# A change to a kernel

A Trainium2 kernel in Tile. Each change is traced through the code before it is run; then its result is given, and at the end why.

## The inputs

From the reference program:

~~~python
D_MODEL = 1024
BATCH = 1
SEQ = 2048
DEPTH = 1
GRID_W = 64
CTX_LEN = 256
HG_DIM = 128
HG_WIDTH = D_MODEL // 2
HG_HEADS = HG_WIDTH // HG_DIM
MLP_WIDTH = D_MODEL - HG_WIDTH
MLP_HEADS = 4
MLP_DIM = MLP_WIDTH // MLP_HEADS
MLP_CHUNK = 128
SCAN_CHUNK = 32
MIX_WIDTH = HG_WIDTH + MLP_WIDTH
PROJ_WIDTH = 5 * HG_WIDTH + 2 * MLP_WIDTH
D_FF = 2816
CONV_W = 3
EPS = 1e-6
kernel_name = "hybrid_hgrn2_gmlp_dit_prefix"
_drawn_inputs = setup_inputs
def setup_inputs(seed: int = 0) -> dict:
    key = jax.random.key(seed)
    ks = jax.random.split(key, 22)
    nrm = jax.random.normal
    L, D, F = DEPTH, D_MODEL, D_FF
    return {
        "x": nrm(ks[0], (BATCH, SEQ, D), jnp.float32),
        "c": nrm(ks[1], (BATCH, D), jnp.float32),
        "ctx": nrm(ks[2], (BATCH, CTX_LEN, D), jnp.float32),
        "c_ctx": nrm(ks[3], (D,), jnp.float32),
        "w_ada": nrm(ks[4], (L, D, 6 * D), jnp.float32) * (0.5 * D ** -0.5),
        "b_ada": nrm(ks[5], (L, 6 * D), jnp.float32) * 0.02,
        "norm_mix": 1.0 + 0.1 * nrm(ks[6], (L, D), jnp.float32),
        "norm_ffn": 1.0 + 0.1 * nrm(ks[7], (L, D), jnp.float32),
        "w_in": nrm(ks[8], (L, D, PROJ_WIDTH), jnp.float32) * D ** -0.5,
        "lb_logits_fwd": nrm(ks[9], (L, HG_WIDTH), jnp.float32),
        "lb_logits_bwd": nrm(ks[10], (L, HG_WIDTH), jnp.float32),
        "hg_norm": 1.0 + 0.1 * nrm(ks[11], (L, HG_WIDTH), jnp.float32),
        "sgu_norm_g": 1.0 + 0.1 * nrm(ks[12], (L, MLP_WIDTH), jnp.float32),
        "sgu_norm_b": 0.02 * nrm(ks[13], (L, MLP_WIDTH), jnp.float32),
        "w_spatial": nrm(ks[14], (L, MLP_HEADS, MLP_CHUNK, MLP_CHUNK), jnp.float32) * MLP_CHUNK ** -0.5,
        "b_spatial": 1.0 + 0.1 * nrm(ks[15], (L, MLP_HEADS, MLP_CHUNK), jnp.float32),
        "w_out": nrm(ks[16], (L, MIX_WIDTH, D), jnp.float32) * MIX_WIDTH ** -0.5,
        "w_up": nrm(ks[17], (L, D, 2 * F), jnp.float32) * D ** -0.5,
        "conv_w": nrm(ks[18], (L, CONV_W, CONV_W, F), jnp.float32) / CONV_W,
        "conv_b": 0.02 * nrm(ks[19], (L, F), jnp.float32),
        "w_down": nrm(ks[20], (L, F, D), jnp.float32) * F ** -0.5,
        "norm_final": 1.0 + 0.1 * nrm(ks[21], (D,), jnp.float32),
    }
def setup_inputs(seed=0):
    import zlib
    import numpy as np
    out = dict(_drawn_inputs(seed))
    spreads = {}
    factors = {'ctx': 200.0,
     'c_ctx': 123.725,
     'hg_norm': 3.737,
     'sgu_norm_g': 3.804,
     'sgu_norm_b': 25.181,
     'b_spatial': 3.641,
     'conv_b': 8.0}
    for name, (base, spread) in spreads.items():
        noise = np.random.default_rng([zlib.crc32(name.encode()), seed]).standard_normal(out[name].shape)
        drawn = base * np.exp(spread * noise) if base else spread * noise
        out[name] = __import__('jax').numpy.asarray(drawn.astype(out[name].dtype))
    for name, factor in factors.items():
        out[name] = (out[name] * factor).astype(out[name].dtype)
    return out
~~~

## The kernel

This version passes the check below. Parts that the changes do not touch are left out, as marked.

~~~python
from contextlib import ExitStack
import numpy as np
import concourse.bass as bass
from concourse import mybir
from concourse.masks import make_identity
from concourse._compat import with_exitstack
F32 = mybir.dt.float32
F32R = mybir.dt.float32r
BF16 = mybir.dt.bfloat16
U8 = mybir.dt.uint8
AF = mybir.ActivationFunctionType
ALU = mybir.AluOpType
PSUM = bass.MemoryType.PSUM
DRAM = bass.MemoryType.DRAM
P = 128
D = 1024
NK = D // P
SEQ = 2048
TH = SEQ // 2
NCH = TH // P
CTX = 256
HW = 512
NH = 4
# ... lines 24 to 29 left out
SB = 32
NB_ = LV.index(SB)
AL = 512
# ... lines 33 to 39 left out
    m.append(np.eye(P, dtype=bool))
    return np.ascontiguousarray(np.stack(m, 1).reshape(P, 8 * P).astype(np.float32))
def view(t, off, dims):
    return bass.AP(t.tensor, t.offset + off, [list(t.ap[0])] + [list(d) for d in dims])
# ... lines 44 to 59 left out
def tile_trunk(ctx, tc, x, c, cx, c_ctx, w_ada, b_ada, norm_mix, norm_ffn, w_in, hg_norm, sgu_g, sgu_b,
# ... lines 61 to 63 left out
    ld = nc.sync.dma_start
    st = nc.sync.dma_start
    pin = tc.keep_in_program_order
    x = x[0]
    w_ada, w_in, w_out, w_up, w_down = w_ada[0], w_in[0], w_out[0], w_up[0], w_down[0]
    cst = ctx.enter_context(tc.tile_pool(name="cst", bufs=1))
    dr = ctx.enter_context(tc.tile_pool(name="dr", bufs=1, space=DRAM))
# ... lines 71 to 91 left out
    def rstd(pool, ss, n, scale, bias=EPS, keep=lambda i: i):
        r = pool.tile([P, 8], F32, tag="rs", name="rs", bufs=2)
        keep(G.tensor_scalar(out=r[:, :n], in0=ss, scalar1=scale, scalar2=bias, op0=ALU.mult, op1=ALU.add))
# ... lines 95 to 97 left out
    def split(hi, lo, raw, eng=None, keep=lambda i: i):
        keep(S.copy(hi, raw))
        (eng or G).tensor_sub(lo, raw, hi.bitcast(F32))
# ... lines 101 to 107 left out
        def add(self, g):
            self.tasks.append(g)
# ... lines 110 to 135 left out
    hg_q, df_q, bg_q = Pump(), Pump(), Pump()
    def slot():
        hg_q.slot()
        df_q.slot()
        bg_q.slot()
    es1, esh, esk, esw = ExitStack(), ExitStack(), ExitStack(), ExitStack()
    with es1:
# ... lines 143 to 145 left out
        pk = esk.enter_context(tc.tile_pool(name="pk", bufs=1, side="right", reuse_waits="tile"))
        ph = esh.enter_context(tc.tile_pool(name="ph", bufs=1, side="right", reuse_waits="tile"))
        wa = [p1.tile([P, NK, TH], F32, tag=t, name="wa", align_bytes=AL) for t in ("xl", "xh")]
        wsT = pm.tile([P, NH, P], F32, name="wsT")
        rh = pm.tile([P, NH, P], F32, name="rh")
        msk = pm.tile([P, NB_, SB], U8, name="msk")
        hf = [pm.tile([P, P], F32, name=f"hf{h}") for h in range(NH)]
        hb = [pm.tile([P, P], F32, name=f"hb{h}") for h in range(NH)]
        tb0 = [pm.tile([P, NCH], F32, name=f"tb0_{h}") for h in range(NH)]
        def bank(tag):
            return ps.tile([P, 512], F32, tag=tag, name=tag, bufs={"pj": 3, "sc": 2, "mi": 3}[tag])
        raws, turn = {"w": [0, 1, 2], "b": [1, 2]}, {"w": 0, "b": 0}
        def raw_tile(use="b"):
            turn[use] += 1
            return p1.tile([P, D], F32, tag=f"raw{raws[use][(turn[use] - 1) % len(raws[use])]}", name="raw")
        w_raw, w_free = {}, [0, 1]
        def load_raw(key):
            raw = raw_tile("w").rearrange("p (k c) -> p k c", c=P)
            ld(raw, w_in[:, key[0]:key[0] + P].rearrange("(k p) c -> p k c", p=P))
            w_raw[key] = raw
        w_late = []
        def split_w(key, late=False):
            if key not in w_raw:
                load_raw(key)
            raw, at = w_raw[key], w_free.pop(0)
            hi = p1.tile([P, NK, P], F32R, tag=f"whi{at}", name="whi", align_bytes=AL)
            lo = p1.tile([P, NK, P], F32R, tag=f"wlo{at}", name="wlo", align_bytes=AL)
            S.copy(hi, raw)
            def low():
                i = V.tensor_sub(lo, raw, hi.bitcast(F32))
                if late:
                    pin(i)
                del w_raw[key]
            w_late.append(low)
            if not late:
                split_low()
            return hi, lo, at
# ... lines 183 to 185 left out
        def put(dst, src, wait=2.5):
            hg_q.later(lambda: pin(st(dst, src)), wait)
        def x_sums():
            return pm.tile([P, 8], F32, tag="xss", name="xss", bufs=2)
        def x_square(xs, ss, i0=0, keep=pin):
            for i, xt in enumerate(xs):
                jk = pm.tile([P, D], BF16, tag="acc", name="xjk")
                keep(S.activation(jk, xt, AF.Square, accum_out=ss[:, i0 + i:i0 + i + 1]))
        def x_scale(xs, ss, keep=pin):
            r = rstd(pm, ss[:, :len(xs)], len(xs), 1.0 / D, keep=keep)
            for i, xt in enumerate(xs):
                keep(V.tensor_scalar(out=xt, in0=xt, scalar1=r[:, i:i + 1], scalar2=None, op0=ALU.mult))
# ... lines 198 to 203 left out
        def x_mod(pt, k, hi, lo, n, eng):
            fl = pm.tile([P, 512], F32, tag="sig", name="xfl", bufs=2)
            modulate(fl[:, :n], pt, 0, k, eng)
            split(hi, lo, fl[:, :n], V)
# ... lines 208 to 210 left out
        ld(cc[:, 0, :], c[0].rearrange("(p k) -> p k", k=8))
        ld(cc[:, 1, :], c_ctx.rearrange("(p k) -> p k", k=8))
        sg = pm.tile([P, 2, 8], F32, name="sg")
        wv = w_ada.rearrange("(p k) e -> p k e", k=8)
        wts, pa, nxt = {}, {}, {}
        pct = [bank("mi"), bank("mi"), bank("mi"), bank("sc")]
        xc = [raw_tile() for i in range(2)]
        acc = ph.tile([P, 2, 512], F32, tag="S", name="acc")
        cw = ph.tile([P, 8 * SB + 34], F32, tag="qs", name="cw")
# ... lines 220 to 222 left out
        def load_ada(g, qs=(0, 1)):
            for q in (qs,) if isinstance(qs, int) else qs:
                t = wa[g // 2][:, 4 * (g % 2) + 2 * q:4 * (g % 2) + 2 * q + 2, :]
                wts[g, q] = t.rearrange("p a (b e) -> p (a b) e", e=512)
                ld(wts[g, q], wv[:, 4 * q:4 * q + 4, g * 512:(g + 1) * 512])
# ... lines 228 to 236 left out
        def ada_columns(g):
# ... lines 238 to 241 left out
            cols = view(pv, 0, [[1, 2], [2, 4]])
            if g < 2:
                V.tensor_add(s1[:, :, sl], cols, view(bcol, 4 * g, [[0, 2], [1, 4]]))
            else:
                V.tensor_mul(a1[:, :, sl], cols, view(nmix, 4 * (g % 2), [[0, 2], [1, 4]]))
                V.tensor_add(a1[:, :, sl], a1[:, :, sl], view(nb, 4 * (g % 2), [[0, 2], [1, 4]]))
# ... lines 248 to 251 left out
        chl = pk.tile([P, NK, CTX], F32R, tag="F", name="ch", align_bytes=AL)
        cll = ph.tile([P, NK, CTX], F32R, tag="Q", name="cl", align_bytes=AL)
        def ctx_mods(k0):
            fls = [pm.tile([P, 512], F32, tag="sig", name="xfl", bufs=2) for i in range(2)]
            def part(i, n, eng):
                modulate(fls[i][:, n * CTX:(n + 1) * CTX], pct[k0 // 2 + i][:, n * CTX:(n + 1) * CTX], 1, k0 + 2 * i + n, eng)
            def hi(i):
                S.copy(chl[:, k0 + 2 * i:k0 + 2 * i + 2, :], fls[i].rearrange("p (k c) -> p k c", c=CTX))
            def lo(i):
                k = slice(k0 + 2 * i, k0 + 2 * i + 2)
                V.tensor_sub(cll[:, k, :], fls[i].rearrange("p (k c) -> p k c", c=CTX), chl[:, k, :].bitcast(F32))
# ... lines 263 to 270 left out
        def key_tile(tag, shape=(P, TH), dtype=F32, name="K"):
            return pk.tile(list(shape), dtype, tag=tag, name=name, bufs=3 if tag == "M" else 2, align_bytes=AL)
        xg = [ph.tile([P, D], F32, tag="vt", name="xg", bufs=2) for i in range(2)]
        xg += [ph.tile([P, D], F32, tag="sgt", name="xg"), key_tile("R", name="xg")]
        x_rows = [x[i * P:(i + 1) * P, :] for i in range(2 * NCH)]
        with tc.manual_schedule():
            load_ada(2)
            for i in range(2):
                ld(xc[i], cx[0][i * P:(i + 1) * P, :])
# ... lines 280 to 285 left out
            load_raw((0, CTX))
            load_ada(1)
            load_raw((HW, CTX))
# ... lines 289 to 302 left out
            ss = x_sums()
            x_square(xc, ss, keep=lambda i: i)
            x_scale(xc, ss, keep=lambda i: i)
            ada_products(0, 0)
            for k in range(NK):
                for i in range(2):
                    o = (k % 2) * 256 + i * P
                    T.transpose(pct[k // 2][:, o:o + P], xc[i][:, k * P:(k + 1) * P], ident)
            ada_products(0, 1)
            ada_copy(0)
            ada_columns(0)
            ada_products(3, 0)
            load_raw((2 * HW, CTX))
            for i in range(4):
                ld(xg[i], x_rows[i])
            ctx_mods(0)
            ada_products(3, 1)
            ada_copy(3)
            nxt[0, CTX] = split_w((0, CTX))
            ada_products(1, 0)
            ada_columns(3)
            opened[0, 0] = bank("pj")
            w_products(opened[0, 0][:, :CTX], nxt[0, CTX], chl, cll, slice(0, CTX), 0, 4)
            nxt[HW, CTX] = split_w((HW, CTX))
            ada_products(1, 1)
# ... lines 328 to 333 stand in the diff
            for k in range(NK):
                pt = bank("mi")
                for i in range(4):
                    pin(T.transpose(pt[:, i * P:(i + 1) * P], xs[i][:, k * P:(k + 1) * P], ident))
                sl = slice(g0 * P, g0 * P + 512)
                x_mod(pt, k, xh[:, k, sl], xl[:, k, sl], 512, S if k % 2 else V)
                if k % 2:
                    yield 1.6
# ... lines 342 to 355 stand in the diff
                if i == 3:
                    x_scale(xs, ss2)
                yield w
# ... lines 359 to 364 stand in the diff
            n = 0
            for g in range(0, NCH, 2):
                for i in range(2):
                    ld(xs[i], x_rows[NCH + g + i])
                yield 6.0
                ss = x_sums()
                x_square(xs, ss)
                x_scale(xs, ss)
                yield 6.0
                for k in range(0, NK, 2):
                    pt = bank("mi")
                    for kk in range(2):
                        for i in range(2):
                            o = kk * 256 + i * P
                            pin(T.transpose(pt[:, o:o + P], xs[i][:, (k + kk) * P:(k + kk + 1) * P], ident))
                    sp = sps[n % 2]
                    n += 1
                    for kk in range(2):
                        sl = slice(kk * 256, kk * 256 + 256)
                        x_mod(pt[:, sl], k + kk, sp[:, 0, sl], sp[:, 1, sl], 256, S)
                    for t, d in ((0, xh_d), (1, xl_d)):
                        st(d[:, k:k + 2, g * P:g * P + 256], sp[:, t, :].bitcast(F32).rearrange("p (k c) -> p k c", k=2))
                    yield 2.2
        def misc():
            mf = pm.tile([P, NB_, SB], F32, tag="gu", name="mf", bufs=2)
            for i in range(0, P, SB):
                ld(mf[i:i + SB], masks.rearrange("p (l j) -> p l j", j=P)[i:i + SB, :NB_, i:i + SB])
            V.tensor_copy(msk, mf)
            yield 1.0
            wsr = pm.tile([P, NH, P], F32, tag="nt", name="wsr", bufs=2)
            ld(wsr, w_sp[0].rearrange("h p q -> p h q"))
            bsb = pm.tile([P, NH, P], F32, tag="nt", name="bsb", bufs=2)
            ld(bsb, b_sp[0:1].broadcast_to([P, NH, P]))
            yield 5.0
            pv = bank("mi")
            for h in range(NH):
                T.transpose(pv[:, h * P:(h + 1) * P], wsr[:, h, :], ident)
            V.tensor_copy(wsT, pv.rearrange("p (h q) -> p h q", q=P))
            yield 2.5
            pv = bank("mi")
            for h in range(NH):
                T.matmul(pv[:, h * P:(h + 1) * P], ones, wsT[:, h, :], start=True, stop=True)
            for h in range(NH):
                V.scalar_tensor_tensor(out=rh[:, h, :], in0=pv[:, h * P:(h + 1) * P], scalar=sgb[:, h:h + 1],
                                       in1=bsb[:, h, :], op0=ALU.mult, op1=ALU.add)
            yield 0.0
        def conv_taps():
            cw = conv_w[0].rearrange("a b (f p) -> (a b f) p", p=P)
            for i in range(2):
                tr = raw_tile()[:99, :P]
                ld(tr, cw[i * 99:(i + 1) * 99, :])
# ... lines 416 to 419 left out
        def level_update(arr, W, B, tot, kk):
            n = W // (2 * B)
            nb = W // B
            o = view(arr, 0, [[2 * B, n], [W + B, 2], [1, B]])
            if kk:
                t = view(tot, nb + 1, [[2, n], [-(nb + 1), 2], [0, B]])
            else:
                t = view(tot, 1, [[2, n], [nb - 1, 2], [0, B]])
            V.tensor_mul(o, o, t)
        def next_tot(tot, W, B):
            nb = W // B
            od = B in (1, 4, 16, 64)
            t2 = ph.tile([P, 2 * (W // (2 if od else 4))], F32, tag=f"T{int(od)}", name="tot")
            t2 = t2[:, :nb].rearrange("p (d n) -> p d n", d=2)
            pin(V.tensor_mul(t2, tot[:, :, 0::2], tot[:, :, 1::2]))
            return t2
        def run_banks(banks, peek=None):
            keys = [(b[0], b[2]) for b in banks]
            tail = [(peek, 512)] if peek is not None else []
            for i, (col, n0, n, sink, pre) in enumerate(banks):
                if pre is not None:
                    pre()
                up = list(dict.fromkeys(keys[i:] + tail))
# ... lines 443 to 449 stand in the diff
                hiT, loT = (chl, cll) if n == CTX else (xh, xl)
                sl = slice(n0, n0 + n)
                k0 = 4 if (i, n0) in opened else 0
                pj = opened.pop((i, n0)) if k0 else bank("pj")
                for k in range(k0, NK):
                    if k and n == 512:
                        slot()
                        if k == 3:
                            split_low()
                        if k == 6 and len(up) > 2 and up[2] not in nxt and not w_raw:
                            load_raw(up[2])
                    w_products(pj[:, :n], (hi, lo), hiT, loT, sl, k, k + 1)
                sink()(n0, n, pj[:, :n])
                slot()
                if keys[i] not in keys[i + 1:]:
                    w_free.append(nxt.pop(keys[i])[2])
        def tile_banks(col, sink, W=TH, pre=None):
            return [(col, n0, min(512, W), sink, pre if n0 == 0 else None) for n0 in range(0, W, 512)]
        def sink_gate(F, K, d_t, d_k):
            def f(n0, n, pj):
                S.activation(F[:, d_t, n0:n0 + n], pj, AF.Sigmoid)
                S.activation(K[:, d_k, n0:n0 + n], pj, AF.Sigmoid, scale=-1.0)
            return f
        def sink_gate_x(F, KS, d):
            def f(n0, n, pj):
                S.activation(F[:, 1 - d, n0:n0 + n], pj, AF.Sigmoid)
                for h in range(2):
                    S.activation(view(KS[(d + h) % 2], n0 + h, [[2, n // 2]]), view(pj, h, [[2, n // 2]]), AF.Sigmoid,
                                 scale=-1.0)
            return f
        def level_keys(M, R, B, tot):
            nb = TH // B
            M2 = key_tile("M")
            if B == P // 2:
                n = TH // (2 * B)
                keep_, over = (0, [[2 * B, n], [1, B]]), (B, [[2 * B, n], [1, B]])
                S.copy(view(M2, *over), view(R, *over))
                for dst, at, o in ((M2, keep_, nb + 1), (R, over, 0)):
                    V.tensor_mul(view(dst, *at), view(M, *at), view(tot, o, [[2, n], [0, B]]))
                return M2
            n = TH // (4 * B)
            pin(S.copy(view(M2, B, [[4 * B, n], [1, 2 * B]]), view(R, B, [[4 * B, n], [1, 2 * B]])))
            for dst, off, step, o, o2 in ((M2, 0, 3 * B, nb + 1, 1 - nb), (R, B, B, 0, nb + 3)):
                at = (off, [[4 * B, n], [step, 2], [1, B]])
                V.tensor_mul(view(dst, *at), view(M, *at), view(tot, o, [[4, n], [o2, 2], [0, B]]))
            return M2
        def sink_v(vt):
            def f(n0, n, pj):
                vc = pm.tile([P, 512], F32, tag="vv", name="vv", bufs=2)
                S.copy(vc[:, :n], pj)
                def g():
                    pt = bank("mi")
                    for i in range(n // P):
                        T.transpose(pt[:, i * P:(i + 1) * P], vc[:, i * P:(i + 1) * P], ident)
                    S.copy(vt[:, n0:n0 + n], pt[:, :n])
                hg_q.later(g, 2.2)
            return f
        def ctx_state(h, F, K, vt):
            tot = F
# ... lines 509 to 515 stand in the diff
                    o = (2 * d + i) * P
                    T.transpose(pt[:, o:o + P], K[:, d, i * P:(i + 1) * P], ident)
            kt = ph.tile([P, 512], F32, tag="on", name="ckt", bufs=2)
            S.copy(kt, pt)
            yield 2.0
            pd = bank("mi")
            for d in range(2):
                for i in range(2):
                    o = (2 * d + i) * P
                    T.matmul(pd[:, o:o + P], kt[:, o:o + P], vt[:, i * P:(i + 1) * P], start=True, stop=True)
            for d, dst in ((0, hf[h]), (1, hb[h])):
                a, b = (0, 1) if d == 0 else (1, 0)
                t = ph.tile([P, P], F32, tag="cdh", name="cdh", bufs=2)
                S.copy(t, pd[:, (2 * d + a) * P:(2 * d + a + 1) * P])
                V.scalar_tensor_tensor(out=dst, in0=t, scalar=tot[:, 1 - d, b:b + 1],
                                       in1=pd[:, (2 * d + b) * P:(2 * d + b + 1) * P], op0=ALU.mult, op1=ALU.add)
            yield 0.0
        def need(q, what):
            while what not in done:
                if hg_q.soon:
                    hg_q.flush()
                    continue
                assert q.tasks
                q.step()
        def marked(g, what):
            yield from g
            done.add(what)
# ... lines 543 to 568 stand in the diff
        sg_d = [dr.tile([P, TH], F32, name=f"sg{h}") for h in range(NH)]
        def sgu(hh, h):
            z, u = {}, {}
            def both(n0):
                if n0 in z and n0 in u:
                    zt = z.pop(n0)
                    G.tensor_mul(zt, zt, u.pop(n0))
                    put(oT_d[hh][:, 4 + h, n0:n0 + 512], zt, 4.0)
            def su(n0, n, pj):
                u[n0] = pm.tile([P, 512], F32, tag="gu", name="gu", bufs=2)
                S.activation(u[n0], pj, AF.Gelu)
                both(n0)
            def sv(n0, n, pj):
                gv = pm.tile([P, 512], F32, tag="vv", name="gv", bufs=2)
                S.activation(gv, pj, AF.Gelu)
                def ln():
                    pt = bank("mi")
                    for i in range(4):
                        T.transpose(pt[:, i * P:(i + 1) * P], gv[:, i * P:(i + 1) * P], ident)
                    bs = pm.tile([P, 4, 6], F32, tag="bs", name="bs", bufs=2)
                    mv = pm.tile([P, 4, 2], F32, tag="mv", name="mv", bufs=2)
# ... lines 590 to 600 left out
                    def mix():
# ... lines 602 to 605 left out
                        V.scalar_tensor_tensor(out=nt.rearrange("p (c q) -> p c q", q=P),
                                               in0=pz.rearrange("p (c q) -> p c q", q=P), scalar=sgg[:, h:h + 1],
                                               in1=view(rh, h * P, [[0, 4], [1, P]]), op0=ALU.mult, op1=ALU.add)
                        z[n0] = nt
                        both(n0)
                    hg_q.later(rows, 3.4)
                    hg_q.later(mix, 7.0)
                hg_q.later(ln, 4.6)
            return su, sv
        def o_out(hh, h, g0, o, sg, what):
            ss = ph.tile([P, 4], F32, tag="oss", name="oss", bufs=4)
            for i in range(4):
                jk = ph.tile([P, P], BF16, tag="ojk", name="ojk", bufs=2)
                S.activation(jk, o[:, i * P:(i + 1) * P], AF.Square, accum_out=ss[:, i:i + 1])
            r = rstd(ph, ss, 4, 1.0 / P)
            def scaled():
                on = ph.tile([P, 512], F32, tag="on", name="on", bufs=2)
                V.tensor_mul(on.rearrange("p (c q) -> p c q", q=P), o.rearrange("p (c q) -> p c q", q=P),
                             view(r, 0, [[1, 4], [0, P]]))
# ... lines 625 to 634 left out
                hg_q.later(gated, 2.6)
            hg_q.later(scaled, 3.2)
# ... lines 637 to 649 left out
        def hg(hh, h, its):
            F, (M, R), qs = its["F"], its["K"], its["qs"]
            kd = ph.tile([P, TH], F32, tag="T1", name="kd")
            V.tensor_add(kd, M, R)
            Q = ph.tile([P, 2, TH], F32, tag="Q", name="Q", align_bytes=AL)
            for d in range(2):
                V.tensor_mul(Q[:, d, :], qs, F[:, d, :])
            yield 6.5
            near = ph.tile([P, NCH, SB], F32, tag="near", name="near")
            def scores(key, query, w, across, dims):
                pb = bank("sc")[:, :NCH * w].rearrange("p (c t) -> p c t", t=w)
                for c in range(NCH):
                    for i in range(0, P, SB):
# ... lines 663 to 666 left out
                        T.matmul(pb[i:i + SB, c, :], key[:, c * P + i:c * P + i + SB], view(query, off, dims),
                                 start=True, stop=True, tile_position=(0, i))
                return pb
            S.copy(near, scores(kd, qs, SB, False, [[1, SB]]))
            done.add((hh, h, "diag"))
            yield 3.6
            tot = F
            sc = None
            for l, B in enumerate(LV):
                if B == SB:
                    if hh and h:
                        need(df_q, (0, h - 1, "gated"))
                    sc = ph.tile([P, NCH, P], F32, tag="S", name="sc")
                if B < SB:
# ... lines 681 to 683 left out
                    V.copy_predicated(near, view(msk, l * SB, [[0, NCH], [1, SB]]), pb)
                else:
                    pb = scores(M, Q, B, True, [[1, B]])
                    for i in range(0, P, B):
                        t = i + B - 2 * (i % (2 * B))
                        S.copy(sc[i:i + B, :, t:t + B], pb[i:i + B])
                        if B == SB:
                            S.copy(sc[i:i + B, :, i:i + B], near[i:i + B])
# ... lines 692 to 697 left out
            if (hh, h) == (1, NH - 1):
                wo_early("F")
            kt = []
            for K in (M, R):
                kt.append(key_tile("M", name="kt"))
                for g in range(0, TH, 512):
                    pt = bank("mi")
                    for i in range(4):
                        o = g + i * P
                        T.transpose(pt[:, i * P:(i + 1) * P], K[:, o:o + P], ident)
                    S.copy(kt[-1][:, g:g + 512], pt)
            if (hh, h) == (1, NH - 1):
# ... lines 710 to 712 left out
            vt = its["vt"]
            fs = ph.tile([P, NCH + 1, P], F32, tag="fs", name="fs")
            bs_ = ph.tile([P, NCH + 1, P], F32, tag="bst", name="bs_")
            for d, dst, o in ((0, fs, 1), (1, bs_, 0)):
                for g in range(0, NCH, 4):
                    pd = bank("mi")
                    for i in range(4):
                        sl = slice((g + i) * P, (g + i + 1) * P)
                        T.matmul(pd[:, i * P:(i + 1) * P], kt[d][:, sl], vt[:, sl], start=True, stop=True)
# ... lines 722 to 731 left out
            for g in range(0, NCH, 4):
                po = bank("mi")
                for i in range(4):
# ... lines 735 to 737 left out
                    T.matmul(o, sc[:, ch, :], vt[:, sl], start=True, stop=False)
# ... lines 739 to 748 left out
            if hh:
                df_q.add(deferred(h))
        def deferred(h):
            Qb = key_tile("M", name="Qb")
            op = ph.tile([P, TH], F32, tag="S", name="op")
            bs2 = ph.tile([P, NCH + 1, P], F32, tag="bst", name="bs2")
            sg = ph.tile([P, NCH + 1, P], F32, tag="fs", name="sg0")[:, :NCH, :].rearrange("p c t -> p (c t)")
            for dst, src in ((bs2[:, :NCH, :], dh_d[h].rearrange("p (c t) -> p c t", t=P)), (Qb, qb_d[h]), (op, op_d[h]),
                             (sg, sg_d[h])):
                pin(ld(dst, src))
# ... lines 759 to 773 left out
        def wo_load(*pair):
            need(bg_q, "wo")
            for i, t in enumerate(pair):
                ld(t.bitcast(F32), wo_d[:, len(wo), i])
            wo.append(pair)
        def wo_early(tags):
            if tags == "F":
                t = pk.tile([P, 2, D], F32R, tag="F", name="wo", align_bytes=AL)
# ... lines 782 to 784 left out
        def ada_blocks():
            todo = [(e, k) for e in range(8) for k in range(0, 8, 2)]
            wts, accs = [], []
            def load(i):
                if i < len(todo):
# ... lines 790 to 792 left out
                    pin(ld(wt, w_ada[:, col:col + 512].rearrange("(p k) e -> p k e", k=8)[:, k:k + 2, :]))
                    wts.append(wt)
            def open_sum(e):
                if e < 8:
                    accs.append(pm.tile([P, 512], F32, tag="acc", name="acc"))
                    G.memset(accs[0], 0.0)
                    pin(ld(accs[0][0:1, :], b_ada[0:1, 2 * D + e * 512:2 * D + e * 512 + 512]))
# ... lines 800 to 833 left out
        def w_down_ops():
            todo = [(j, slice(n * 512, n * 512 + 512)) for n in range(2) for j in range(NF // 2)]
            raw_, g = [], None
            def load(i):
                if i < len(todo):
                    j, cl = todo[i]
                    raw_.append(raw_tile().rearrange("p (a c) -> p a c", a=2))
                    pin(ld(raw_[-1], w_down[2 * j * P:2 * (j + 1) * P, cl].rearrange("(a p) c -> p a c", p=P)))
            load(0)
            load(1)
            for i, (j, cl) in enumerate(todo):
                if j == 0:
                    g = pm.tile([P, 512], F32, tag="acc", name="g2")
                    pin(ld(g, g_d[1:2, cl].broadcast_to([P, 512])))
                    yield 4.0
                raw = raw_.pop(0)
                pin(V.tensor_mul(raw, raw, view(g, 0, [[0, 2], [1, 512]])))
# ... lines 851 to 855 left out
        def w_out_ops():
            todo = [(k, slice(n * 512, n * 512 + 512)) for n in range(2) for k in range(NK)]
            raw_, g = [], None
            def load(i):
                if i < len(todo):
                    k, cl = todo[i]
                    raw_.append(raw_tile())
                    pin(ld(raw_[-1][:, :512], w_out[k * P:(k + 1) * P, cl]))
            load(0)
            load(1)
            for i, (k, cl) in enumerate(todo):
                if k == 0:
                    g = pm.tile([P, 512], F32, tag="acc", name="g1")
                    pin(ld(g, g_d[0:1, cl].broadcast_to([P, 512])))
# ... lines 870 to 887 left out
        def head(hh, h):
            prev = (hh, h - 1) if h else (hh - 1, NH - 1)
            before = (hh, h - 2) if h > 1 else (hh - 1, NH - 2 + h)
            t = {}
            def pre_s():
                if hh and h:
                    need(hg_q, (*prev, "gated"))
                elif prev[0] >= 0:
                    need(hg_q, (*prev, "sgt"))
                t["sgt"] = ph.tile([P, TH], F32, tag="sgt", name="sgt")
            def pre_v():
                if before[0] >= 0:
                    need(hg_q, (*before, "end"))
                t["vt"] = ph.tile([P, TH], F32, tag="vt", name="vt", bufs=2)
            def pre_q():
                if prev[0] >= 0:
                    need(hg_q, (*prev, "diag"))
                t["qs"] = ph.tile([P, TH], F32, tag="qs", name="qs")
            def pre_g():
                if prev[0] >= 0:
                    need(hg_q, (*prev, "first"))
                else:
                    need(bg_q, "x1")
                    raws["w"] = [0]
                    bg_q.add(ada_blocks())
                    bg_q.add(conv_taps())
                    bg_q.add(w_down_ops())
                    bg_q.add(marked(w_out_ops(), "wo"))
                t["F"] = pk.tile([P, 2, TH], F32, tag="F", name="F", align_bytes=AL)
                t["K"] = [key_tile("M"), key_tile("R")]
            def post():
                hg_q.add(marked(hg(hh, h, t), (hh, h, "end")))
            ff = tile_banks(0 * HW + h * P, lambda: sink_gate_x(t["F"], t["K"], 0), TH, pre_g)
            fb = tile_banks(1 * HW + h * P, lambda: sink_gate_x(t["F"], t["K"], 1))
            def sink_g():
                f = silu(t["sgt"], 1.0)
                def g(n0, n, pj):
                    f(n0, n, pj)
                    if hh == 0 and n0:
                        def keep_():
                            pin(st(sg_d[h], t["sgt"]))
                            done.add((0, h, "sgt"))
                        hg_q.later(keep_, 2.5)
                return g
            return {"g": tile_banks(4 * HW + h * P, sink_g, TH, pre_s),
                    "t": tile_banks(2 * HW + h * P, lambda: sink_v(t["vt"]), TH, pre_v),
                    "q": tile_banks(3 * HW + h * P, lambda: silu(t["qs"], float(P) ** -0.5), TH, pre_q),
                    "b": [ff[0], fb[0], ff[1], fb[1]]}, post
# ... lines 936 to 942 stand in the diff
        def with_post(banks, post):
            col, n0, n, sink, pre = banks[0]
            def both():
                post()
                if pre is not None:
                    pre()
            return [(col, n0, n, sink, both)] + banks[1:]
        made, posts = {}, {}
        def part(hh, name):
            h = int(name[1])
            if name[0] in "uv":
                if (hh, h, "s") not in made:
                    made[hh, h, "s"] = sgu_banks(hh, h)
                return made[hh, h, "s"][:2] if name[0] == "v" else made[hh, h, "s"][2:]
            if (hh, h) not in made:
                made[hh, h], posts[hh, h] = head(hh, h)
            return made[hh, h][name[0]]
        def sequence(hh, names, post):
            out_ = []
            for name in names.split():
                two = [part(hh, n) for n in name.split("+")]
                out_ += with_post([b_ for pair in zip(*two) for b_ in pair], post)
                last = name == "q0" if name[1] == "0" and hh else name[0] == "b"
                post = posts[hh, int(name[1])] if last else lambda: None
            return out_, post
        xa = part(0, "g0")
        xa = [(xa[0][0], 0, 512, xa[0][3], lambda p=xa[0][4]: (need(bg_q, "x0a"), p())),
              (xa[1][0], 512, 512, xa[1][3], lambda: need(bg_q, "x0b"))]
# ... lines 971 to 977 stand in the diff
        seq += rest
        run_banks(seq, 0)
        for q in range(0, TH, 512):
            for k in range(0, NK, 2):
                ld(xh[:, k:k + 2, q:q + 512].bitcast(F32), xh_d[:, k:k + 2, q:q + 512])
                ld(xl[:, k:k + 2, q:q + 512].bitcast(F32), xl_d[:, k:k + 2, q:q + 512])
        seq, post = sequence(1, "b0 q0 t0 g0 q1 b1 t1 v0 g1 q2 b2 t2 u0 g2 q3 b3 t3 v1 g3 u1 v2 u2 v3 u3", post)
        first_o = []
        def open_wo():
            while hg_q.tasks or df_q.tasks:
                hg_q.flush()
                (hg_q if hg_q.tasks else df_q).step()
            hg_q.flush()
            bg_q.drain()
            hg_q.flush()
            esh.close()
            pw = esw.enter_context(tc.tile_pool(name="pw", bufs=1, side="right", reuse_waits="tile"))
            first_o.append(lambda: pw.tile([P, 2, NK, P], F32R, tag="o", name="o", align_bytes=AL))
            early = len(wo)
            def load():
                raw = raw_tile().rearrange("p (k c) -> p k c", c=P)
                ld(raw, oT_d[0][:, :, 0:P])
# ... lines 1000 to 1005 left out
                split(o[:, 0], o[:, 1], raw, V, pin)
                first_o.append(o)
                yield 0.0
            bg_q.add(load())
        i = len(seq) - 4
        pre0 = seq[i][4]
        def wo_hook():
            if pre0 is not None:
                pre0()
            nxt[seq[-1][0], 512] = split_w((seq[-1][0], 512))
# ... lines 1016 to 1018 left out
        bg_q.drain()
        hg_q.flush()
    esx, esp = ExitStack(), ExitStack()
    pb = ctx.enter_context(tc.tile_pool(name="pb", bufs=1, reuse_waits="tile"))
    px = esx.enter_context(tc.tile_pool(name="px", bufs=1, reuse_waits="tile"))
# ... lines 1024 to 1027 left out
    def ubank():
        return ps2.tile([P, 512], F32, tag="up", name="up", bufs=4)
# ... lines 1030 to 1039 left out
    class Unit:
# ... lines 1041 to 1044 left out
        def load_half(self, k):
            col = self.f * P + (FF if self.kind == "g" else 0)
            raw = raw_tile2(self.slots[k])
            ld(raw, w_up[k * 512:(k + 1) * 512, col:col + 2 * P].rearrange("(k p) c -> p k c", p=P))
# ... lines 1049 to 1052 left out
        def prep(self, i):
# ... lines 1054 to 1060 left out
            split(hi, lo, (a11, a12, self.s2, a11, a21, a12, a22)[i])
# ... lines 1062 to 1081 left out
    prods = [(u, i) for _, u, i in sorted(prods, key=lambda t: t[0])]
# ... lines 1083 to 1094 left out
    with tc.tile_pool(name="po", bufs=1, reuse_waits="tile") as po:
        def second_norm(hh, g0, xs, ss, bank_, first, step):
            r = rstd(px, ss, 2, 1.0 / D)
            for i in range(2):
                V.tensor_scalar(out=xs[i], in0=xs[i], scalar1=r[:, i:i + 1], scalar2=None, op0=ALU.mult)
            yield first
            cl = slice(g0 // 2 * P, g0 // 2 * P + P)
            for k in range(4):
                pt = bank_()
                for kk in range(2):
                    for i in range(2):
                        o = kk * 256 + i * P
                        T.transpose(pt[:, o:o + P], xs[i][:, (k + 4 * kk) * P:(k + 4 * kk + 1) * P], ident)
                yf = c_tile()
                fl = yf.bitcast(F32)
                for kk, dims in ((0, [[7 * P, 2], [1, P]]), (1, [[4 * P, 2], [1, P]])):
                    kq = k + 4 * kk
                    S.activation(view(fl, kk * P, dims), pt[:, kk * 256:kk * 256 + 256].rearrange("p (i c) -> p i c", c=P),
                                 AF.Identity, bias=s2[:, kq:kq + 1], scale=a2[:, kq:kq + 1])
                V.tensor_sub(fl[:, 3:5, :], view(fl, 7 * P, [[-2 * P, 2], [1, P]]), view(fl, 0, [[7 * P, 2], [1, P]]))
# ... lines 1115 to 1123 left out
                split(hi[:, a:, :], yf[:, a:7, :], fl[:, a:7, :], V)
# ... lines 1125 to 1129 left out
        def fetch_o(t):
            hh, g = tiles[t]
            raw = raw_tile2(2 * (t % 2 == 0)).rearrange("p a b -> p (a b)").rearrange("p (k c) -> p k c", c=P)
            ld(raw, oT_d[hh][:, :, g * P:(g + 1) * P])
            return raw
        def split_o(t, raw):
            o = po.tile([P, 2, NK, P], F32R, tag="o", name="o", align_bytes=AL) if t % 2 else first_o[0]()
            split(o[:, 0], o[:, 1], raw, V, pin)
            return o
        def fetch_x(t):
            xt = raw_tile2(2 if t == nt_ - 1 else 1 + 2 * (t % 2))
            ld(xt.rearrange("p a b -> p (a b)"), x[t * P:(t + 1) * P, :])
# ... lines 1142 to 1145 left out
        xs = []
        for t, (hh, g) in enumerate(tiles):
            if g % 2 == 0:
                ss = px.tile([P, 2], F32, tag="ss", name="ss", bufs=2)
# ... lines 1150 to 1160 left out
            for n in range(2):
                for k in range(NK):
                    mm3(pd[:, n, :], o[:, 0, k, :], o[:, 1, k, :], wo[k][0][:, n * 512:(n + 1) * 512],
                        wo[k][1][:, n * 512:(n + 1) * 512], k == 0, k == NK - 1)
                    bg_q.slot()
# ... lines 1166 to 1171 left out
            S.activation(pd.rearrange("p a b -> p (a b)"), xn, AF.Square, accum_out=ss[:, g % 2:g % 2 + 1])
            if t + 1 == nt_:
                units[1].load_half(1)
            xs.append(xn)
            if g % 2:
                bg_q.drain()
                how = (ubank, 6.0, 3.0) if t + 1 < nt_ else (lambda: dbank()[:, 0, :], 9.0, 4.5)
                bg_q.add(second_norm(hh, g - 1, xs, ss, *how))
                bg_q.at = T.t
                bg_q.step()
                xs = []
# ... lines 1183 to 1188 left out
    B = [[xah[:, i] if i < NR else None, xal[:, i] if i < NR - 1 else None] for i in range(7)]
# ... lines 1190 to 1192 left out
        B[i][w] = yfar[:, n]
    def load_b(hh, i, w):
        ld(B[i][w].bitcast(F32), yd[hh][:, w, i])
# ... lines 1196 to 1199 left out
    for i in range(4):
        V.memset(view(gp[i], 0, [[(RH + 1) * RW, 2], [1, RW]]), 0.0)
        V.memset(view(gp[i], 0, [[RW, RH + 2], [RW - 1, 2]]), 0.0)
    def g_rows(hh, f, n2):
        return view(gp[f % 4], (1 + 2 * n2) * RW + 1, [[4 * RW, 4], [RW, 2], [1, GW]])
    def v_cols(hh, f, n2):
        return view(vals[hh, f], hh * GW + n2 * P, [[2 * P, 4], [1, P]])
    vals, work, tapped = {}, [], set()
    out_v, back, stores = [0], [], []
    def edge(hh, f):
        e = edges[:, f % 4]
        if hh:
            ld(e[:, 0, :], gs_d[f][:, 1, :])
            ld(e[:, 1, :], as_d[f])
        return e
    def conv(hh, f, e):
# ... lines 1216 to 1233 left out
        vt = v_tile()
        if hh == 0:
            pin(S.activation(vt[:, :TH - GW], cp[:, :TH - GW], AF.Gelu))
            S.copy(e[:, 0, :], cp[:, TH - GW:])
            S.dma_start(gs_d[f][:, 1, :], e[:, 0, :])
            pin(G.memset(vt[:, TH - GW:TH], 1.0))
        else:
            pin(S.activation(vt[:, GW:], cp, AF.Gelu))
            S.activation(e[:, 0, :], e[:, 0, :], AF.Gelu)
            pin(G.tensor_mul(vt[:, :GW], e[:, 0, :], e[:, 1, :]))
        vals[hh, f] = vt
# ... lines 1245 to 1257 left out
    def need(which, key):
        while key not in which:
            if not conv_step():
                if not back:
                    put_stores(len(prods))
                back.pop(0)
                out_v[0] -= 1
    def put_m(hh, f):
        stores.append((now[0] + 3, hh, f))
    def put_stores(n):
        while stores and stores[0][0] <= n:
            _, hh, f = stores.pop(0)
            vt = vals[hh, f]
            if hh == 0:
                pin(st(m_d[f][:, :TH - GW], vt[:, :TH - GW]))
                pin(st(as_d[f], vt[:, TH - GW:TH]))
            else:
                pin(st(m_d[f][:, TH - GW:], vt))
# ... lines 1276 to 1278 left out
    def after(u, i, p):
        hh, f, kind = u.hh, u.f, u.kind
        if i == 0:
            t = pf.tile([P, 2 * 512], F32, tag="keep", name="keep", bufs=2)
# ... lines 1283 to 1291 left out
        c, n2, add = {1: (0, 0, u.u), 4: (1, 1, u.u3), 5: (0, 1, u.u3), 6: (1, 0, u.u)}[i]
        if kind == "g":
            if f >= 4:
                need(tapped, (hh, f + c - 4))
            V.tensor_add(g_rows(hh, f + c, n2), quad(p, kind), quad(add, kind))
        else:
            need(vals, (hh, f + c))
# ... lines 1299 to 1310 left out
        if kind == "g" and i == 6:
            for ff in (f, f + 1):
                if hh == 0:
                    st(gs_d[ff][:, 0, :], gp[ff % 4][:, RH, 1:GW + 1])
                else:
                    ld(gp[ff % 4][:, 0, 1:GW + 1], gs_d[ff][:, 0, :])
# ... lines 1317 to 1340 left out
    for n, (u, i) in enumerate(((2, 4), (2, 6), (1, 4))):
        def load(n=n):
            t = raw_tile2((3, 0, 1)[n]).rearrange("p a b -> p (a b)")
            ld(t, a_src(0, 0, n))
# ... lines 1345 to 1347 left out
    for n, (u, i) in enumerate(prods):
# ... lines 1349 to 1354 left out
        for k in range(4):
            mm3(p, hi[:, k, :], lo[:, k, :], B[i][0][:, k, :], B[i][1][:, k, :], k == 0, k == 3)
            bg_q.slot()
        if n == 11:
            bg_q.drain()
# ... lines 1360 to 1369 left out
        if n == NP - 8:
            ts = [c_tile().rearrange("p a b -> p (a b)").bitcast(F32) for i in range(2)]
            wr = [ts[j // 2][:, j % 2 * 512:j % 2 * 512 + 512] for j in range(3)]
            for j in range(3):
                ld(wr[j], b_src(0, 0, j))
# ... lines 1375 to 1385 left out
    ps3 = ctx.enter_context(tc.tile_pool(name="ps3", bufs=1, space=PSUM, reuse_waits="tile"))
# ... lines 1387 to 1394 left out
    pd_ = ctx.enter_context(tc.tile_pool(name="pd", bufs=1, reuse_waits="tile"))
# ... lines 1396 to 1411 left out
    def get(t, src):
        ld(t, src)
# ... lines 1414 to 1467 left out
    def square(t, ss, scale=1.0):
        jk = pd_.tile([P, D], BF16, tag="jk", name="jk")
        S.activation(jk[:, :t.shape[-1]], t, AF.Square, scale=scale, accum_out=ss)
# ... lines 1471 to 1473 left out
        pin(V.scalar_tensor_tensor(out=t, in0=t, scalar=r, in1=nf, op0=ALU.mult, op1=ALU.mult))
# ... lines 1475 to 1484 left out
    def odd_sum(i, pd):
        o, ss = odd[i], odd_ss[i]
        pin(V.tensor_sub(o[:, 0, :], o[:, 0, :], pd))
        S.activation(pd, o[:, 0, :], AF.Square, scale=D ** -0.5, accum_out=ss[:, 0:1])
    def odd_out(i):
        o, ss = odd[i], odd_ss[i]
        r = ss[:, 2:3]
        G.tensor_add(r, ss[:, 0:1], ss[:, 1:2])
# ... lines 1493 to 1497 left out
        pin(V.scalar_tensor_tensor(out=o[:, 0, :], in0=o[:, 0, :], scalar=r, in1=nf[:, :512], op0=ALU.mult, op1=ALU.mult))
# ... lines 1499 to 1501 left out
    def sums_behind(q, i):
# ... lines 1503 to 1519 left out
        elif q == 5:
            def f():
                ss = pd_.tile([P, 2], F32, name=f"ess{i}")
                r = even_r[i] = ss[:, 1:2]
                square(flat(e), ss[:, 0:1])
                G.tensor_scalar(out=r, in0=ss[:, 0:1], scalar1=1.0 / D, scalar2=EPS, op0=ALU.mult, op1=ALU.add)
# ... lines 1526 to 1548 left out
    for n in range(3, 7 * NJ - NB):
# ... lines 1550 to 1552 left out
        if n in range(4, 4 + NCH):
            ld(flat(even[n - 4]), xn_d[n - 4])
        if n == 2 * NJ - 3:
            ld(nf, norm_final.rearrange("(o d) -> o d", o=1).broadcast_to([P, D]))
# ... lines 1557 to 1582 left out
_INS = ["x", "c", "ctx", "c_ctx", "w_ada", "b_ada", "norm_mix", "norm_ffn", "w_in", "hg_norm", "sgu_norm_g", "sgu_norm_b",
# ... lines 1584 to 1597 left out
~~~

## The check

Each version is built for the chip and then run in the instruction-level simulator with its race detector on. The run must end, and the outputs must be finite and agree with the reference within bounds. A version can fail by a data race, a semaphore race, a deadlock, NaN or inf, wrong values, a read of memory that it has not written, or a refusal by the build. The simulator fills memory that was never written with NaN and refuses most reads of bytes that still belong to an earlier tile. Tile gives a tile its slot at its first write; tiles of one tag take their slots in the order in which the code first writes them, while other ready work may be reordered; a deadlock over slots is found when the kernel is built. The race detector takes semaphore waits and drains, with what follows from them, as order. Queue order serves between TensorE's matmuls and transposes, except in the row-tile case below; on another engine it does not order a compute instruction's write after an earlier compute instruction's read, whatever the distance. It also counts as data races, when nothing orders them, two engines on one PSUM bank and 32-partition quadrant, reads included; two matmuls from different row tiles of one tiling mode into one bank and quadrant; and two Pool instructions in which different Q7 cores both read or both write the same 16 partitions, the cores being counted from each operand's start partition. A wait on an engine's compute instruction covers its earlier compute instructions. Most reads of SBUF or PSUM bytes last written under another tensor's name are refused, padding included.

## Change 1, to the kernel above

~~~diff
--- before.py
+++ after.py
@@ -328,6 +328,8 @@
             ada_copy(1)
             ada_columns(1)
             ctx_mods(4)
+            xss = x_sums()
+            x_square(xg[:2], xss, keep=lambda i: i)
         xl = p1.tile([P, NK, TH], F32R, tag="xl", name="xl", align_bytes=AL)
         xh = p1.tile([P, NK, TH], F32R, tag="xh", name="xh", align_bytes=AL)
         def x_first(g0, xs):
@@ -342,14 +344,18 @@
         done = set()
         def x_start():
             xs = [key_tile(t, name="xk") for t in "MMMR"]
-            ss, ss2 = x_sums(), x_sums()
-            for q in range(2):
-                x_square(xg[2 * q:2 * q + 2], ss, 2 * q)
-                for i in range(2 * q, 2 * q + 2):
-                    pin(ld(xs[i], x_rows[4 + i]))
-                if q:
-                    x_scale(xg, ss)
-                yield 2.0
+            ss = x_sums()
+            x_square(xg[2:], ss)
+            yield 1.0
+            x_scale(xg[:2], xss)
+            for i in (0, 1):
+                pin(ld(xs[i], x_rows[4 + i]))
+            yield 1.0
+            x_scale(xg[2:], ss)
+            for i in (2, 3):
+                pin(ld(xs[i], x_rows[4 + i]))
+            yield 1.0
+            ss2 = x_sums()
             for i, w in enumerate(x_first(0, xg)):
                 if i in (1, 2):
                     x_square(xs[2 * i - 2:2 * i], ss2, 2 * i - 2)
@@ -359,6 +365,7 @@
             done.add("x0a")
             yield 3.0
             yield from x_first(4, xs)
+            df_q.add(marked(misc(), "misc"))
         def x_second():
             xs = [key_tile("M", name="xk2") for i in range(2)]
             sps = [key_tile(t, (P, 2, 512), F32R, "sp") for t in "MR"]
@@ -443,7 +450,7 @@
                 split_low()
                 for key in up[:2]:
                     if key not in nxt:
-                        nxt[key] = split_w(key, n == 512 and key != up[0])
+                        nxt[key] = split_w(key, raws["w"] == [0] and key != up[0])
                 if len(up) > 2 and up[2] not in w_raw and up[2] not in nxt and any(k[1] == CTX for k in up[:3]):
                     load_raw(up[2])
                 hi, lo, at = nxt[keys[i]]
@@ -509,7 +516,9 @@
             for B in LV:
                 level_update(K, CTX, B, tot, True)
                 tot = next_tot(tot, CTX, B)
-            yield 9.5
+                if B in (2, 8):
+                    yield 1.5
+            yield 4.0
             pt = bank("mi")
             for d in range(2):
                 for i in range(2):
@@ -543,26 +552,26 @@
         cS = ph.tile([P, 4, CTX], F32, tag="S", name="cS")
         cf = ph.tile([P, NCH + 1, P], F32, tag="fs", name="cf")
         cb = ph.tile([P, NCH + 1, P], F32, tag="bst", name="cb")
-        sets = [(cS[:, 0:2, :], cS[:, 2:4, :], view(cb, 0, [[1, CTX]])),
+        cx_ = ph.tile([P, 2, 2, CTX], F32, tag="T1", name="cx_")
+        cn = ph.tile([P, CTX], F32, tag="near", name="cn")
+        sets = [(cx_[:, 0], cx_[:, 1], cn), (cS[:, 0:2, :], cS[:, 2:4, :], view(cb, 0, [[1, CTX]])),
                 (view(cf, 0, [[CTX, 2], [1, CTX]]), view(cf, 2 * CTX, [[CTX, 2], [1, CTX]]), view(cb, CTX, [[1, CTX]]))]
         bg_q.add(marked(x_start(), "x0b"))
-        bg_q.add(marked(misc(), "misc"))
         bg_q.add(marked(x_second(), "x1"))
         banks = []
         for h in range(NH):
-            F, K, vt = sets[h % 2]
+            F, K, vt = sets[h % 3]
             def pre(h=h):
-                if h >= 2:
-                    need(hg_q, ("ctx", h - 2))
-                if h:
-                    F, K, vt = sets[(h - 1) % 2]
-                    hg_q.add(marked(ctx_state(h - 1, F, K, vt), ("ctx", h - 1)))
+                if h == 3:
+                    need(hg_q, ("ctx", 0))
+                for i in (0, 1) if h == 2 else (2,) if h == 3 else ():
+                    hg_q.add(marked(ctx_state(i, *sets[i]), ("ctx", i)))
             banks += tile_banks(0 * HW + h * P, lambda F=F, K=K: sink_gate(F, K, 1, 0), CTX, pre)
             banks += tile_banks(1 * HW + h * P, lambda F=F, K=K: sink_gate(F, K, 0, 1), CTX)
             banks += tile_banks(2 * HW + h * P, lambda vt=vt: sink_v(vt), CTX)
         ctx_banks = banks
         def ctx_last():
-            hg_q.add(marked(ctx_state(NH - 1, *sets[1]), ("ctx", NH - 1)))
+            hg_q.add(marked(ctx_state(NH - 1, *sets[0]), ("ctx", NH - 1)))
         qb_d = [dr.tile([P, TH], F32, name=f"qb{h}") for h in range(NH)]
         op_d = [dr.tile([P, TH], F32, name=f"op{h}") for h in range(NH)]
         dh_d = [dr.tile([P, TH], F32, name=f"dh{h}") for h in range(NH)]
@@ -936,7 +945,7 @@
         def sgu_banks(hh, h):
             t = {}
             def pre():
-                need(bg_q, "misc")
+                need(df_q, "misc")
                 t["s"] = sgu(hh, h)
             cu, cv = 5 * HW + h * P, 6 * HW + h * P
             return tile_banks(cv, lambda: t["s"][1], TH, pre) + tile_banks(cu, lambda: t["s"][0])
@@ -971,7 +980,7 @@
         parts = {"c": ctx_banks, "g": xa, "v": part(0, "t0"), "q": part(0, "q0"), "s": part(0, "v0") + part(0, "u0"),
                  "t": part(0, "v1") + part(0, "u1")}
         seq = []
-        for item in "c c c c c c g c g v c v q c q s c s s c s t c t t t".split():
+        for item in "c c c c c c c g c c g v c v q c q s c s s s t t t t".split():
             seq.append(parts[item].pop(0))
         assert not any(parts.values())
         rest, post = sequence(0, "b0 g1 t1 q1 b1 g2 t2 q2 b2 g3 t3 q3 v2 b3 u2 v3+u3", ctx_last)
~~~

### Trace

1. The diff, in order.
 - After `ctx_mods(4)`: a new `xss` (pool `pm`, tag "xss", bufs 2) and an unpinned `x_square(xg[:2], xss, ...)`, which also takes tag "acc".
 - `x_start`: squares, scales and the four loads into `xs` (tags "M", "M", "M", "R") are regrouped. `ss2` is created later.
 - `misc()` is queued on `df_q` at the end of `x_start`, and `sgu_banks` now calls `need(df_q, "misc")`.
 - `split_w`'s `late` argument becomes `raws["w"] == [0] and key != up[0]`.
 - `ctx_state`: yields inside the level loop, then 4.0 in place of 9.5.
 - New tiles `cx_` (pool `ph`, tag "T1", [P,2,2,256] F32) and `cn` (tag "near", [P,256]). There are three context sets, heads use `sets[h % 3]`, and the state tasks are queued at other points.
 - The order of the `c`, `g`, `s` and `t` banks changes.

2. Does "xss" run out of slots? After the context's own `ss`, first writes come in the order `xss`, `ss`, `ss2`, with two slots. `ss2` is first written by `x_square(xs[2 * i - 2:2 * i], ss2, 2 * i - 2)` at i = 1. The last reader of `xss` is the `rstd` inside `x_scale(xg[:2], xss)`, issued after the first yield and before `ss2` is touched. Nothing before that reader needs `ss2`, so the slot comes back.

3. Are the columns right? `x_square(xg[:2], xss)` writes columns 0 and 1 of `xss`, and `x_square(xg[2:], ss)` writes columns 0 and 1 of `ss`. `x_scale` slices `ss[:, :len(xs)]`, two columns, and multiplies tile i by `r[:, i:i + 1]`. Every column read has been written, and all four `xg` tiles are scaled once before `x_first(0, xg)` transposes them. The Square is an ACTIVATE from SBUF with an accumulator output, a legal form. This part closes.

4. Can `need(df_q, "misc")` hit `assert q.tasks`? The add runs after `yield from x_first(4, xs)`, and `marked` records "x0b" only after that generator ends. The second `g` bank's pre calls `need(bg_q, "x0b")`, and both `g` items precede the first `s` in the new string. The task is therefore queued before it is needed, and the marker is set when it ends.

5. Does the bank string still empty `parts`? Counting `c c c c c c c g c c g v c v q c q s c s s s t t t t`: c is 7+2+1+1+1 = 12, g 2, v 2, q 2, s 4, t 4. There are 4 heads times 3 context banks = 12, and the others match, so `assert not any(parts.values())` holds.

6. Set rotation. Heads 0, 1, 2, 3 get sets 0, 1, 2, 0. At h = 2 the pre queues `ctx_state` for 0 and 1. At h = 3 it runs `need(hg_q, ("ctx", 0))`, then queues state 2. `ctx_last` uses `sets[0]`, which is head 3's set. Heads and buffers agree at trace level.

7. `cn`: [P,256] F32 is 1024 bytes, and `near` in `hg` is [P, NCH, SB] = 8·32 = 256 elements, the same size. Its next user under that tag is `hg`, whose task for head 0 is queued after `ctx_last`'s post. The last reader of `cn` is the state of head 3, traced before it. No cycle appears there.

8. `cx_` and its tag: who else writes tag "T1" while `cx_` is live? `next_tot` contains `od = B in (1, 4, 16, 64)` and `t2 = ph.tile([P, 2 * (W // (2 if od else 4))], F32, tag=f"T{int(od)}", name="tot")`. `int(True)` is 1, so odd levels take tag "T1". Neither call gives `bufs`, and `ph` is opened with `bufs=1`, so "T1" has one slot. The size, 4·256 = 1024 floats, equals `kd`'s [P, TH], so space is not the issue.

9. Does `ctx_state` reach such a level? Its printed loop is `for B in LV: level_update(K, CTX, B, tot, True); tot = next_tot(tot, CTX, B)` with `tot = F`. The definition of LV is left out, but F has 256 entries per direction, and the non-zero branch reads `view(tot, nb + 1, [[2, n], [-(nb + 1), 2], [0, B]])` with nb = W // B. That indexing fits a [2, 256] array only for nb = 256, so the first B is 1, and `od` is true on the first trip.

10. First trip for head 0, by hand. F = `cx_[:, 0]`, K = `cx_[:, 1]`, B = 1. `level_update` multiplies K in place by entries of F. Then `next_tot` makes a "T1" tile of 2·128 = 256 floats, cut to nb = 256 and viewed as [2, 128]. Its first write is `V.tensor_mul(t2, tot[:, :, 0::2], tot[:, :, 1::2])`, with F, inside `cx_`, as the input.

11. What must happen before that write? The tile gets its slot at the first write, and the only "T1" slot belongs to `cx_`, released only after all its accessors. Those accessors include the very multiply that wants the slot, since it reads F. The second trip, B = 2, also runs `V.tensor_mul(o, o, t)` on K in `cx_` with t taken from the new "T1" tile. After the loop, `T.transpose(pt[:, o:o + P], K[:, d, i * P:(i + 1) * P], ident)` reads `cx_`, and head 3's `sink_gate` writes it again. The new tile waits for `cx_`; `cx_`'s last accesses wait for the new tile.

12. Could another path avoid it? Writers of `cx_` come earlier: the sinks of head 0's two gate banks run before `ctx_state(0)` is queued at h = 2, so `cx_` holds the slot by then. In a middle case, head 1 with `cS` on tag "S", the "T1" tile also comes while `cx_` is still needed by head 3, another wait of the same kind. The even level B = 2 takes "T0", which nothing new occupies. The old sets lay on "S", "fs" and "bst" and never on "T1"; the conflict is new. The extra yields at B = 2 and 8 change only when the instructions are issued.

13. The `late` condition affects only when `low()` runs and is pinned. `run_banks` calls `split_low()` at its start and at k == 3, though the Pump and `split_low` bodies are left out. No failure is shown there.

14. Weighing. The cycle of steps 8 to 11 is present on every schedule, because the instruction that must obtain the slot itself reads the tile that holds it, and the slot count is one. Deadlocks over slots are found while the kernel is built, before any value or race could be examined. The remaining hunks close on printed lines. The forecast is a deadlock over the "T1" slot of pool `ph`, met first at the B = 1 product of head 0's context state.

Verdict before the run: it deadlocks (chance of passing: 4 in 100).

### Result

The version was refused by the build.

~~~text
IndexError: pop from empty list
  line 1604, in kernel: tile_trunk(tc, *args, out[0])
  line 988, in tile_trunk: run_banks(seq, 0)
  line 453, in run_banks: nxt[key] = split_w(key, raws["w"] == [0] and key != up[0])
  line 170, in split_w: raw, at = w_raw[key], w_free.pop(0)
~~~

## Trying a fix

The message says that `w_free.pop(0)` found no free weight slot, at the `split_w` call in `run_banks`. `w_free` starts as `[0, 1]`, and a slot returns only after a key's last bank. In the new string's `g c c g`, the first `g` holds its key and the eighth `c` key. At that `c`, `up[:2]` holds the eighth and ninth `c` keys, while `g`, still due, keeps a slot: the ninth is a third. Step 5 counted banks only. A repair must leave one `c` between the two `g` items; moving the first `g` behind the eighth `c` keeps every later bank in place. The "T1" cycle of steps 8 to 11 lies behind: odd context totals need other bytes, and "on" has two slots, otherwise used by `ckt` in this phase.

~~~diff
--- before.py
+++ after.py
@@ -437,5 +437,6 @@
             nb = W // B
             od = B in (1, 4, 16, 64)
-            t2 = ph.tile([P, 2 * (W // (2 if od else 4))], F32, tag=f"T{int(od)}", name="tot")
+            tag, bufs = ("on", 2) if od and W == CTX else (f"T{int(od)}", 1)
+            t2 = ph.tile([P, 2 * (W // (2 if od else 4))], F32, tag=tag, name="tot", bufs=bufs)
             t2 = t2[:, :nb].rearrange("p (d n) -> p d n", d=2)
             pin(V.tensor_mul(t2, tot[:, :, 0::2], tot[:, :, 1::2]))
@@ -981,5 +982,5 @@
                  "t": part(0, "v1") + part(0, "u1")}
         seq = []
-        for item in "c c c c c c c g c c g v c v q c q s c s s s t t t t".split():
+        for item in "c c c c c c c c g c g v c v q c q s c s s s t t t t".split():
             seq.append(parts[item].pop(0))
         assert not any(parts.values())
~~~

Each bank now needs at most two weight keys, and the string still holds 12 `c`, 2 `g` and 4 `s`. The largest odd context total has 256 floats, inside "on" with 512. At most two odd totals, or the last one and `ckt`, are live in one state, so slots come back if the queue runs states one after another, which rests on left-out lines. The remaining risk is the order of context states and deferred copies, or a fault not yet reached. Chance of passing: 77 in 100.

The patched version passed the check.

The run confirms that the two edits together pass; the patched version was not run on a chip. The order edit cures the weight-slot fault and puts the first `g` one bank later. "A repair must leave one `c`" is too strict: at most one. Neither edit ran alone, so no run proves the need for the "on" edit or the "T1" cycle; the queue order is a guess at left-out lines, as the forecast said.

## Why change 1 failed

`run_banks` takes a weight slot for each of the next two distinct keys and gives one back only `if keys[i] not in keys[i + 1:]`. A key that already holds a slot and is still due outside those two therefore makes a third, against `w_free = [0, 1]`. The rule comes from the code. Before the change the order itself protected these lines: `g c g` left one key between the two `g` banks.

On a chip. The build refuses this version, so no program exists and nothing reaches a chip.

The trace in hindsight. What step 5 says is true, but it is too narrow: it checked the new string only by counting letters against `assert not any(parts.values())`. The false sentence is step 14's "The remaining hunks close on printed lines", which took an exhausted list to mean a valid order. The trace never walked the string through `up = list(dict.fromkeys(keys[i:] + tail))`, `for key in up[:2]` and the release test. Eleven letters of the string were enough to see it.

Step 13 stood at `split_w` but looked only at when `low()` runs, not at the slot it takes.

Step 14 ranked the "T1" deadlock as first met. The build stopped while the bank list was still being traced in Python, and the message says nothing of "T1". The cycle of steps 8 to 11 follows from the printed lines, but no run showed it: the patched version keeps `cx_` on "T1" and moves the odd context totals to "on", so it does not contain that cycle.

To carry over. When the order of work items is changed and a fixed list of slots is taken by look-ahead and returned at an item's last use, walk the new order and count the live keys at each step; counting that every item is consumed proves nothing about the slots.
